# A change to a kernel

A Trainium2 kernel in raw Bass. Each change is traced through the code before it is run; then its result is given, and at the end why.

## The inputs

From the reference program:

~~~python
D_MODEL = 1024
BATCH = 1
SEQ = 128
DEPTH = 1
DEC_BATCH = 1
DEC_SEQ = 512
PAST_LEN = 128
GRID_W = 64
RMS_EPS = 1e-6
S5_WIDTH = D_MODEL // 2
S5_GROUP = 16
S5_GROUPS = S5_WIDTH // S5_GROUP
S5_STATE = 64
HG_HEADS = 4
HG_DK = 128
HG_DV = (D_MODEL // 2) // HG_HEADS
HG_WIDTH = HG_HEADS * HG_DV
HG_KW = HG_HEADS * HG_DK
HG_CHUNK = 64
N_EXPERTS = 16
N_GROUPS = 4
EXPERTS_PER_GROUP = N_EXPERTS // N_GROUPS
TOP_K = 2
D_FF = D_MODEL
MOE_BLOCK = 128
IN_COLS = S5_WIDTH + 3 * HG_KW + 2 * HG_WIDTH + 2 * D_MODEL
IN_SPLITS = (S5_WIDTH, S5_WIDTH + HG_KW, S5_WIDTH + 2 * HG_KW, S5_WIDTH + 3 * HG_KW,
             S5_WIDTH + 3 * HG_KW + HG_WIDTH, S5_WIDTH + 3 * HG_KW + 2 * HG_WIDTH,
             S5_WIDTH + 3 * HG_KW + 2 * HG_WIDTH + D_MODEL)
kernel_name = 'hybrid_s5_hgrn2_moe_diffusion_step'
~~~

The reference program's inputs, by name, type and shape:

~~~text
x_prompt: float32 [1, 128, 1024]
x_sample: float32 [1, 512, 1024]
state_s5_re: float32 [1, 1, 2, 32, 64]
state_s5_im: float32 [1, 1, 2, 32, 64]
state_hg: float32 [1, 1, 2, 4, 128, 128]
c: float32 [1, 1024]
c_ctx: float32 [1024]
w_ada: float32 [1, 1024, 6144]
b_ada: float32 [1, 6144]
norm1_w: float32 [1, 1024]
norm2_w: float32 [1, 1024]
w_in: float32 [1, 1024, 5120]
s5_lam_re: float32 [1, 2, 32, 64]
s5_lam_im: float32 [1, 2, 32, 64]
s5_log_step: float32 [1, 2, 32]
s5_b_re: float32 [1, 32, 64, 16]
s5_b_im: float32 [1, 32, 64, 16]
s5_c_re: float32 [1, 32, 16, 64]
s5_c_im: float32 [1, 32, 16, 64]
s5_d: float32 [1, 32, 16]
s5_w_glu: float32 [1, 512, 512]
s5_b_glu: float32 [1, 512]
hg_lb_logits: float32 [1, 2, 512]
hg_norm_w: float32 [1, 512]
w_br_s5: float32 [1, 512, 1024]
w_br_hg: float32 [1, 512, 1024]
w_out: float32 [1, 1024, 1024]
router_w: float32 [1024, 16]
router_b: float32 [16]
moe_w_gate: float32 [1, 16, 1024, 1024]
moe_w_up: float32 [1, 16, 1024, 1024]
moe_w_down: float32 [1, 16, 1024, 1024]
norm_f_w: float32 [1024]
~~~

## The kernel

This version passes the check below. Parts that the changes do not touch are left out, as marked.

~~~python
import numpy as np
import concourse.bass as bass
from concourse import mybir
from contextlib import ExitStack
F32 = mybir.dt.float32
I32 = mybir.dt.int32
U8 = mybir.dt.uint8
ALU = mybir.AluOpType
ACT = mybir.ActivationFunctionType
AX = mybir.AxisListType
P = 128
D = 1024
KD = D // P
SAMPLE = 512
# ... lines 15 to 17 left out
CH = TOK // P
SCH = SAMPLE // P
EPS = 1e-6
BLK = 8
NB = TOK // BLK
SB = SAMPLE // BLK
PB = PROMPT // BLK
GROUPS, STATE, GC = 32, 64, 16
# ... lines 26 to 30 left out
HEADS = 4
LEVELS = 7
TINY = 2.0 ** -60
EXPERTS, EGROUPS, EPG = 16, 4, 4
MB = 64
OVER = (2 * TOK - EXPERTS) // MB
NBLK = EXPERTS + OVER
X_ROWS = (NBLK + 2) * MB
Y_ROWS = NBLK * MB
DFF = 1024
KF = DFF // P
# ... lines 42 to 48 left out
K_STEP = 10
SMALL = {}
_at = 0
# ... lines 52 to 58 stand in the diff
CONST = {"ident": (0, 128), "ones": (128, 128), "before": (256, 128), "reset_f": (384, 640), "reset_b": (1024, 640),
         "lower": (1664, 16), "eps": (1680, 1), "select": (1682, 2)}
CONST_COLS = 1696
def hybrid_step(nc, x_t, x_rows, pos_rows, small, const, masks, stream, w_out, norm_f, hg_state, router_w,
                w_gate, w_up, w_down, y_rows, s5_new, hg_new):
    ctx = ExitStack()
    with ctx:
        def sem(name):
            return ctx.enter_context(nc.semaphore(name))
        base = nc.sbuf_base
        base = (base + 63) // 64 * 64
        def at(name, offset, shape, dt=F32):
            return nc.alloc_sbuf_tensor_at(name, shape, dt, offset=base + offset)
# ... lines 72 to 101 left out
        ring0 = top[0]
# ... lines 103 to 150 left out
        diag = at("row_diag", qs0 + 33280, [P, 2, 512])
        a2_row = at("scale2_row", pool0, [P, 2, D])
        b2_row = at("shift2_row", pool0 + 8192, [P, 2, D])
        wo = at("w_out_sb", pool0 + 30720, [P, KD, D])
        xp = at("x_and_pos", pool0 + 63488, [P, 2, 2, D])
        x2 = at("x2", small_end, [P, CH, D])
# ... lines 157 to 168 stand in the diff
        ada_rows2 = [at(f"ada_rows2_{i}", pool0 + 51200 + 2048 * i, [P, GRP * P]) for i in range(3)]
        ada_rows2 += [ada_rows, ada_rows2[0]]
        rt = at("router_tiles", gone, [P, 24, CH * EXPERTS])
        rcmp = at("router_compare", gone + 24 * 320, [P, 2, CH * EXPERTS * EPG])
        rint = at("router_ints", gone + 24 * 320 + 2560, [P, 80], I32)
        rms2 = at("row_rms", gone + 24 * 320 + 2560 + 320, [P, 8 * CH])
        rw = at("router_w_sb", gone + 24 * 320 + 2560 + 512, [P, KD, EXPERTS])
        assert gone + 24 * 320 + 2560 + 512 + 512 <= small_end
        w_slot = [at(f"expert_w{s}", end - (s + 1) * 4096, [P, KD, P]) for s in range(3 * KF)]
        x_blk = at("x_block", qs0, [P, D])
        x_blk_t = at("x_block_t", qs0 + 4096, [P, KD, MB])
        act_t = at("act_t", qs0 + 8192, [P, KF, MB])
        y_blk = at("y_block", qs0 + 12288, [P, 512])
# ... lines 182 to 185 left out
        ps = ctx.enter_context(nc.psum_tensor("ps", [P, 8, 512], F32))
# ... lines 187 to 192 left out
        def bank(job):
            return ps[:, 6 + job % 2, :]
        u_dram = nc.dram_tensor("u_scratch", [4, P, BLK, NB], F32, kind="Internal").ap()
        g_dram = nc.dram_tensor("g_scratch", [GROUPS, GC, BLK, NB], F32, kind="Internal").ap()
        x_sorted = nc.dram_tensor("x_sorted", [X_ROWS, D], F32, kind="Internal").ap()
# ... lines 198 to 211 left out
        x_scattered = sem("x_scattered")
        gu_in = [sem(f"gu_in{s}") for s in range(KF)]
        dn_in = [sem(f"dn_in{s}") for s in range(KF)]
        route_ready = sem("route_ready")
# ... lines 216 to 222 left out
        act_took = sem("act_took")
        u_stored = sem("u_stored")
        u_loaded = sem("u_loaded")
        zeroed = sem("zeroed")
# ... lines 227 to 237 left out
        x_blk_in = sem("x_blk_in")
        y_copied = sem("y_copied")
        y_free = sem("y_free")
        xt_done = sem("xt_done")
        y_stored = sem("y_stored")
# ... lines 243 to 248 stand in the diff
        step_ready = sem("step_ready")
        lb_sub = sem("lb_sub")
        lb_exp = sem("lb_exp")
# ... lines 252 to 262 left out
        for_dve = sem("for_dve")
        node_ready = sem("node_ready")
        dve_took = sem("dve_took")
# ... lines 266 to 269 left out
        xt_copied = sem("xt_copied")
# ... lines 271 to 293 left out
        for name, count in (("ada1a", 3), ("ss1", 1), ("ada1b", 1), ("u", 4), ("v", 5), ("gt", 8), ("x", 8), ("ff", 4), ("fb_a", 2),
                            ("y", 4), ("fb_b", 2), ("q_a", 2), ("glu", 4), ("q_b", 2), ("ada2", 5), ("kt", 10), ("fill", 8), ("head", 9), ("gate", 12), ("h2t", 10)):
            A[name] = n
            n += count
# ... lines 298 to 304 stand in the diff
            a, m = SMALL[name]
            return sm[:, a:a + m]
        def con(name):
            a, m = CONST[name]
            return cst[:, a:a + m]
        def bc(ap, axis, m):
            shape = list(ap.shape)
            return ap.unsqueeze(axis).broadcast_to(tuple(shape[:axis] + [m] + shape[axis:]))
        ident, ones = con("ident"), con("ones")
        TOTAL, DEST = NBLK, NBLK + 1
        START = DEST + 2 * CH
        EXPERT = START + EXPERTS
        IN_MERGE = 12
        H2_JOBS = "T0 T1 L0 T2 L1 T3 L2 T4 L3 L4".split()
        def h2_job(kind, c):
            return A["h2t"] + H2_JOBS.index(kind + str(c))
# ... lines 321 to 326 left out
            return A["head"] + HEAD_JOBS.index(f"G{n}") if n < 4 else A["gate"] + n - 4
        def squares_job(c):
            return A["head"] + HEAD_JOBS.index(f"S{c}")
# ... lines 330 to 336 stand in the diff
            return A["fill"] + 2 * i
        def g_job(i):
            return A["fill"] + 2 * i + 1
        def node_job(s, c):
            return V["node"] + s * CH + c + min(4, (s + 1) // 3)
# ... lines 342 to 347 left out
        def _(sp):
            sp.dma_start(sm[:, :], small).then_inc(small_in, 16)
            sp.dma_start(x_tt[:, :, :], x_t).then_inc(x_in, 16)
            for s in range(RING):
                sp.dma_start(ring[:, s, :, :], stream[s, :, :, :]).then_inc(tile_in[s], 16)
                if s == 1:
                    sp.dma_start(cst[:, :], const).then_inc(const_in, 16)
            sp.dma_start(mask_f[:, :, :], masks).then_inc(masks_in, 16)
            with sp.Fori(1, TILES // RING) as i:
                for s in range(RING):
                    sp.wait_ge(tile_used, i * RING + (s - RING + 1))
                    sp.dma_start(ring[:, s, :, :], stream[bass.ds(i * RING + s, 1), :, :, :]
                                 .rearrange("a p k c -> p (a k) c")).then_inc(tile_in[s], 16)
            for t in range(TILES // RING * RING, TILES):
                sp.wait_ge(tile_used, t - RING + 1)
                sp.dma_start(ring[:, t % RING, :, :], stream[t, :, :, :]).then_inc(tile_in[t % RING], 16)
            sp.wait_ge(y_hg_ready, CH)
            sp.dma_start(wo[:, :, :], w_out).then_inc(wo_in, 16)
            sp.wait_ge(hg_out, 32)
            for c in range(2):
                sp.dma_start(xp[:, c, 0, :], x_rows[c, :, :]).then_inc(xp_in[c], 16)
                sp.dma_start(xp[:, c, 1, :], pos_rows[c, :, :]).then_inc(xp_in[c], 16)
            sp.wait_ge(tile_used, TILES)
            sp.dma_start(nf_row[:, :], norm_f[0:1, :].partition_broadcast(P)).then_inc(norm_f_in, 16)
            for c in range(2, CH):
                sp.wait_ge(x2_ready, c - 1)
                sp.dma_start(xp[:, c % 2, 0, :], x_rows[c, :, :]).then_inc(xp_in[c % 2], 16)
                if c < SCH:
                    sp.dma_start(xp[:, c % 2, 1, :], pos_rows[c, :, :]).then_inc(xp_in[c % 2], 16)
            sp.wait_ge(h2_ready, CH)
# ... lines 378 to 387 stand in the diff
                b = sp.value_load(rint[0:1, bass.ds(n + START, 1)], min_val=0, max_val=NBLK)
                e = sp.value_load(rint[0:1, bass.ds(n + EXPERT, 1)], min_val=0, max_val=EXPERTS - 1)
                for f in range(KF):
                    sp.wait_ge(gu_done, b * KF + (f + 1))
                    sp.dma_start(w_slot[3 * f][:, :, :], w_gate[bass.ds(e, 1), f, :, :, :]
                                 .rearrange("a p k c -> p (a k) c")).then_inc(gu_in[f], 16)
                    sp.dma_start(w_slot[3 * f + 1][:, :, :], w_up[bass.ds(e, 1), f, :, :, :]
                                 .rearrange("a p k c -> p (a k) c")).then_inc(gu_in[f], 16)
                for f in range(KF):
                    sp.wait_ge(down_done, b * KF + (f + 1))
                    sp.dma_start(w_slot[3 * f + 2][:, :, :], w_down[bass.ds(e, 1), f, :, :, :]
                                 .rearrange("a p k c -> p (a k) c")).then_inc(dn_in[f], 16)
            for c in range(CH):
                sp.wait_ge(fin_ready, c + 1)
                sp.dma_start(y_rows[c, :, :], fin[c][:, :]).then_inc(out_done, 16)
            sp.wait_ge(out_done, 16 * CH)
            sp.wait_ge(s5_out, 16)
# ... lines 405 to 412 left out
        ZEROED = 16 * ((X_ROWS + P - 1) // P + (OVER * MB + P - 1) // P - 2)
        @block.gpsimd
        def _(pool):
            steps = [0]
            def done(ins):
                steps[0] += 1
                ins.then_inc(pool_step, 1)
                pool.wait_ge(pool_step, steps[0])
# ... lines 421 to 423 left out
            pool.wait_ge(act_took, A["u"] + 4)
# ... lines 425 to 431 left out
            for r in range(0, X_ROWS, P):
                n = min(P, X_ROWS - r)
                pool.dma_start(x_sorted[r:r + n, :].rearrange("r (h d) -> r h d", h=2), bc(zero[0:n, :], 1, 2))\
                    .then_inc(zeroed, 16)
            for r in range(EXPERTS * MB, Y_ROWS, P):
                n = min(P, Y_ROWS - r)
                pool.dma_start(y_sorted[r:r + n, :].rearrange("r (h d) -> r h d", h=2), bc(zero[0:n, :], 1, 2))\
                    .then_inc(zeroed if r < Y_ROWS - 2 * P else y_stored, 16)
            pool.wait_ge(zeroed, ZEROED)
# ... lines 441 to 445 left out
            pool.wait_ge(act_took, A["y"] + 4)
# ... lines 447 to 461 left out
            pool.wait_ge(zeroed, ZEROED)
            pool.wait_ge(dest_ready, 1)
            pool.wait_ge(h2_ready, CH)
            for c in range(CH):
                for j in range(2):
                    pool.indirect_dma_start(out=x_sorted, out_offset=bass.IndirectOffsetOnAxis(ap=dest(c, j), axis=0),
                                            in_=h2[:, c, :], in_offset=None).then_inc(x_scattered, 16)
            pool.wait_ge(route_ready, 1)
            pool.sem_inc(y_copied, 1)
            blocks = pool.value_load(rint[0:1, TOTAL:TOTAL + 1], min_val=EXPERTS, max_val=NBLK)
            with pool.Fori(0, NBLK) as i:
                with pool.If(i < blocks):
# ... lines 474 to 476 left out
                    for half in range(2):
                        pool.dma_start(y_sorted[bass.ds(i * MB, MB), 512 * half:512 * half + 512],
                                       y_blk[MB * half:MB * half + MB, :]).then_inc(y_stored, 16)
                pool.nop()
            pool.wait_ge(y_stored, blocks * 32 + 32)
# ... lines 482 to 489 left out
        def _(act):
# ... lines 491 to 495 left out
            nc.scalar.activation(lt[:, 2, :], par("log_step"), ACT.Exp).then_inc(step_ready, 1)
            act.wait_ge(lb_sub, 1)
            nc.scalar.activation(lb[:, :], lb[:, :], ACT.Exp).then_inc(lb_exp, 1)
            def take(job, out, func, src=None, **kw):
                act.wait_ge(for_act, job + 1)
                nc.scalar.activation(out, pair(job) if src is None else src, func, **kw).then_inc(act_took, 1)
# ... lines 502 to 523 left out
            for m in range(4):
# ... lines 525 to 528 left out
                last.then_inc(act_took, 1)
# ... lines 530 to 532 left out
            for n in range(8):
                d, ri, half = n // 4, n // 2 % 2, n % 2
# ... lines 535 to 537 left out
            for n in range(8):
                d, ri, half = n // 4, n // 2 % 2, n % 2
                job = A["x"] + n
                c0 = d * 32 + ri * PAIRS + 8 * half
                src = pair(job).rearrange("p a (i b) -> p a i b", b=NB)
# ... lines 543 to 546 left out
                nc.scalar.activation(xh[:, SB + 1:NB + 1, c0:c0 + 8].rearrange("p s (a i) -> p a i s", a=2), two,
                                     ACT.Copy).then_inc(act_took, 1)
# ... lines 549 to 593 left out
            for n in range(10):
                d, c = divmod(n, CH)
                if n == CH:
                    act.wait_ge(for_dve, V["kv"] + 4)
                job = A["kt"] + n
                take(job, kd_t[:, c, :, :].rearrange("p h d -> p (h d)"), ACT.Copy, pair_flat(job)[:, 0, :])
            for n in range(len(STEPS)):
                exp_in_place(3 + n)
                if n % 3 == 1 and n < 12:
                    i = n // 3
                    act.wait_ge(for_dve, (V["ada2"] if i == 0 else end_job(i - 1)) + 1)
# ... lines 605 to 610 left out
            act.wait_ge(act_took, g_job(3) + 1)
            nc.scalar.activation(g_hg[:, :, :], g_hg[:, :, :], ACT.Silu).then_inc(g_ready, 1)
            def square_o(c):
                act.wait_ge(for_dve, V["o"] + c + 1)
                nc.scalar.activation(o_sq[:, c % 2, :, :], bank(V["o"] + c).rearrange("p (h t) -> p h t", h=HEADS),
                                     ACT.Square).then_inc(osq_ready, 1)
            def rstd_o(*chunks):
                for c in chunks:
                    if c >= 2:
                        act.wait_ge(dve_took, V["o"] + c - 1)
# ... lines 621 to 623 left out
                for c in chunks:
                    act.wait_ge(act_took, squares_job(c) + 1)
# ... lines 626 to 642 left out
            for n in range(4, 2 * KD):
                act.wait_ge(dve_took, br_job(n - 4, 1) + 1)
# ... lines 645 to 652 left out
            def take_h2(c):
                job = h2_job("T", c)
                act.wait_ge(for_act, job + 1)
                nc.scalar.activation(h2_t[c][:, :, :].rearrange("p (a k) t -> p a k t", a=2),
                                     pair_flat(job).rearrange("p a (k t) -> p a k t", t=P), ACT.Copy)\
                    .then_inc(act_took, 1)
# ... lines 659 to 672 left out
            take_logit(2)
            take_h2(4)
            take_logit(3)
# ... lines 676 to 692 stand in the diff
                        act.wait_ge(gu_done, i * KF + f + 1)
                        nc.scalar.activation(silu[:, f % 2, :], ps[:, f % 2, 0:MB], ACT.Silu).then_inc(silu_ready, 1)
                    act.wait_ge(xt_done, i + 2)
# ... lines 696 to 702 stand in the diff
                    .then_inc(fss_sum, 1)
                act.wait_ge(fss_sum, c + 1)
                nc.scalar.activation(rms2[:, 24 + c:25 + c], rms2[:, 16 + c:17 + c], ACT.Sqrt, scale=1.0 / D, bias=eps)\
                    .then_inc(fss_ready, 1)
        @block.vector
        def _(dve):
# ... lines 709 to 715 left out
            def done(ins):
                note(ins)
                settle()
            def took(ins, job):
                ins.then_inc(dve_took, 1)
                dve.wait_ge(dve_took, job + 1)
            def pos_add():
                xs = x_tt[:, :, 0:SAMPLE].rearrange("p k (r c) -> p k r c", c=64)
                row = bc(par("pos_row").rearrange("p (k r) -> p k r", r=8), 3, 64)
# ... lines 725 to 729 left out
            def norm2(c):
# ... lines 731 to 735 left out
                vec.tensor_tensor(h2[:, c, :], h2[:, c, :], b2_row[:, cv, :], ALU.add).then_inc(h2_ready, 1)
# ... lines 737 to 745 left out
            vec.tensor_tensor(lb[:, :], par("lb_logits"), par("lb_logits"), ALU.subtract).then_inc(lb_sub, 1)
# ... lines 747 to 815 left out
            def vectors(job, j0, count):
                dve.wait_ge(for_dve, job + 1)
                bias = bc(par("b_ada")[:, j0:j0 + count], 2, 2)
                src = bank(job)[:, 0:2 * count].rearrange("p (j v) -> p j v", v=2)
                took(vec.tensor_tensor(mod[:, j0:j0 + count, :], src, bias, ALU.add), job)
            dve.wait_ge(act_took, A["ss1"] + 1)
# ... lines 822 to 851 left out
            def take_kernels():
                for n in range(4):
                    job = V["k"] + n
                    dve.wait_ge(for_dve, job + 1)
                    src = bank(job).rearrange("p (j d c) -> p j d c", j=2, d=2)
# ... lines 857 to 883 left out
            dve.wait_ge(act_took, A["x"] + 8)
# ... lines 885 to 923 left out
            dve.wait_ge(act_took, A["ff"] + 4)
# ... lines 925 to 928 left out
            dve.wait_ge(act_took, fb_job(3) + 1)
# ... lines 930 to 933 left out
            for m in range(4):
                dve.wait_ge(act_took, A["glu"] + m + 1)
                out = y_s5[:, m, :].rearrange("p (b t) -> p t b", t=BLK)
                src = g_t[:, m, :].rearrange("p (t b) -> p t b", t=BLK)
                gate = sig_glu[:, :, :].rearrange("p a n -> p (a n)").rearrange("p (t b) -> p t b", t=BLK)
                vec.tensor_tensor(out, src, gate, ALU.mult).then_inc(glu_used, 1)
# ... lines 940 to 952 left out
            dve.wait_ge(act_took, q_job(3) + 1)
# ... lines 954 to 957 left out
            for n in range(8):
# ... lines 959 to 961 left out
                dve.wait_ge(for_dve, job + 1)
                src = bank(job).rearrange("p (h v) -> p h v", h=HEADS)
                if c == SCH:
                    last = vec.tensor_copy(st[:, d, SCH, :, :], src)
                else:
                    to = c + 1 if d == 0 else c - 1
# ... lines 968 to 974 left out
            def take_diag():
                for c in range(CH):
                    job = V["diag"] + c
                    dve.wait_ge(for_dve, job + 1)
                    took(vec.tensor_tensor(att[:, c, :, :], bank(job).rearrange("p (h t) -> p h t", h=HEADS),
                                           bc(ident, 1, HEADS), ALU.mult), job)
            def take_nodes(s):
                d, l = STEPS[s]
                dve.wait_ge(mask_ready, 1)
                half = (P // 2) >> l
# ... lines 985 to 987 left out
                for c in range(CH):
                    job = node_job(s, c)
                    dve.wait_ge(for_dve, job + 1)
                    of = mask[:, d * LEVELS + l, :].rearrange("p (n w c) -> p n w c", w=2, c=half)[:, :, side, :]
                    vec.copy_predicated(queries(att[:, c, :, :].rearrange("p h t -> p (h t)")), bc(of, 1, HEADS),
                                        queries(bank(job))).then_inc(dve_took, 1)
# ... lines 994 to 997 left out
            for s, (d, l) in enumerate(STEPS):
                half = (P // 2) >> l
# ... lines 1000 to 1026 left out
            dve.wait_ge(dve_took, V["o"])
# ... lines 1028 to 1037 left out
            for c in range(CH):
                job = V["o"] + c
                dve.wait_ge(rstd_ready, c + 1)
                dve.wait_ge(for_dve, job + 1)
                took(vec.tensor_tensor(o_sb[:, :, :], bank(job).rearrange("p (h t) -> p h t", h=HEADS),
                                       orms[:, c % 2, :, :], ALU.mult), job)
                for h in range(HEADS):
                    last = vec.scalar_tensor_tensor(y_hg[:, h, c * P:(c + 1) * P], o_sb[:, h, :],
                                                    par("hg_norm")[:, h:h + 1], g_hg[:, h, c * P:(c + 1) * P],
                                                    ALU.mult, ALU.mult)
                last.then_inc(y_hg_ready, 1)
                dve.wait_ge(y_hg_ready, c + 1)
            ROWS = ((g1_row, mod[:, 16:24, :]), (a2_row, scale2[:, :, :]), (b2_row, mod[:, 24:32, :]),
# ... lines 1051 to 1058 stand in the diff
                dve.wait_ge(for_dve, job + 1)
                took(vec.tensor_copy(ROWS[n // 4][0][:, n // 2 % 2, 512 * (n % 2):512 * (n % 2) + 512], bank(job)), job)
            make_diag(0)
            for m in range(KD):
                for w in range(2):
                    dve.wait_ge(act_took, gate_job(2 * m + w) + 1)
                    for a in range(2):
                        job = br_job(2 * m + w, a)
                        dve.wait_ge(for_dve, job + 1)
                        out = mtmp[:, a, :] if w == 0 else merged[:, m, a * HALF:(a + 1) * HALF]
                        took(vec.tensor_tensor(out, bank(job)[:, 0:HALF], gates[:, m % 2, w, a, :], ALU.mult), job)
                    n = 2 * m + w
                    if n < IN_MERGE:
# ... lines 1072 to 1077 stand in the diff
            for c in range(CH):
                cv = 0 if c < SCH else 1
                dve.wait_ge(xp_in[c % 2], 32 * (c // 2) + (32 if c < SCH else 16))
# ... lines 1081 to 1091 stand in the diff
            N_SC, N_SEL, N_RANK, N_GS, N_GR, N_M, N_W, N_D5, N_POS, N_CAR, N_CNT, N_OV, N_INC, N_OB, N_START, \
                N_AFTER, N_ROW, N_T1, N_T2, N_A, N_B = range(21)
            cmp1 = rcmp[:, 0, :].rearrange("p (g j k) -> p g j k", j=EPG, k=EPG)
# ... lines 1095 to 1124 left out
            dve.wait_ge(for_dve, job + 1)
            pre = bank(job)
            note(vec.tensor_copy(rt[:, N_T2, :], pre[:, 80:160]))
            took(vec.tensor_copy(rt[:, N_POS, :], pre[:, 0:80]), job)
            settle()
            for c in range(1, CH):
                if c == 1:
                    done(vec.tensor_copy(tile3(N_CAR)[:, 1, :], tile3(N_T2)[:, 0, :]))
                else:
                    done(vec.tensor_tensor(tile3(N_CAR)[:, c, :], tile3(N_CAR)[:, c - 1, :], tile3(N_T2)[:, c - 1, :],
# ... lines 1135 to 1140 stand in the diff
            done(vec.tensor_scalar(ov, cnt, 1.0 / MB, None, ALU.mult))
            done(vec.tensor_tensor(over, bc(ov, 2, more), bc(par("count")[:, 1:1 + more], 1, EXPERTS), ALU.is_gt))
            done(vec.tensor_reduce(ov, over, AX.X, ALU.add))
            place, key, turn = (rt[:, N_GR, 20 + 16 * j:36 + 16 * j] for j in range(3))
            ids = par("count")[:, 0:EXPERTS]
            sq1, sq2 = (rcmp[:, j, 0:EXPERTS * EXPERTS].rearrange("p (e o) -> p e o", e=EXPERTS) for j in range(2))
            done(vec.scalar_tensor_tensor(key, cnt, float(EXPERTS), ids, ALU.mult, ALU.add))
            done(vec.memset(key[:, 0:1], -1.0))
            done(vec.tensor_tensor(sq1, bc(key, 2, EXPERTS), bc(key, 1, EXPERTS), ALU.is_gt))
# ... lines 1150 to 1170 left out
            vec.tensor_copy(rint[:, DEST:DEST + 2 * CH], rt[:, N_D5, 0:10]).then_inc(dest_ready, 1)
            own = bc(par("count")[:, 0:NBLK], 2, EXPERTS)
            r1 = rcmp[:, :, :].rearrange("p a n -> p (a n)")[:, 0:NBLK * EXPERTS].rearrange("p (j e) -> p j e", j=NBLK)
            done(vec.tensor_tensor(r1, own, bc(after, 1, NBLK), ALU.is_ge))
            done(vec.tensor_reduce(rt[:, N_T1, 0:NBLK], r1, AX.X, ALU.add))
            note(vec.tensor_copy(rint[:, 0:NBLK], rt[:, N_T1, 0:NBLK]))
            done(vec.tensor_tensor(sq2, bc(ids, 2, EXPERTS), bc(place, 1, EXPERTS), ALU.is_equal))
            done(vec.tensor_tensor(sq1, sq2, bc(start, 1, EXPERTS), ALU.mult))
            note(vec.tensor_reduce(turn, sq1, AX.X, ALU.add))
            done(vec.tensor_tensor(sq2, sq2, bc(ids, 1, EXPERTS), ALU.mult))
            done(vec.tensor_reduce(key, sq2, AX.X, ALU.add))
            done(vec.tensor_reduce(ob[:, 0:1], after, AX.X, ALU.max))
            note(vec.tensor_copy(rint[:, TOTAL:TOTAL + 1], ob[:, 0:1]))
# ... lines 1184 to 1194 stand in the diff
            with dve.Fori(0, NBLK) as i:
                with dve.If(i < blocks):
                    for f in range(KF):
                        dve.wait_ge(silu_ready, i * KF + f + 1)
                        vec.tensor_tensor(act_t[:, f, :], silu[:, f % 2, :], ps[:, 2 + f % 2, 0:MB], ALU.mult)\
# ... lines 1200 to 1202 left out
                    vec.tensor_copy(y_blk[:, :], ps[:, 4, :]).then_inc(y_copied, 1)
# ... lines 1204 to 1215 left out
        def _(pe):
            mm = nc.tensor.matmul
            def act_bank(job):
                if job >= 3:
                    pe.wait_ge(act_took, job - 2)
            def dve_bank(job):
                if job >= 2:
                    pe.wait_ge(dve_took, job - 1)
# ... lines 1224 to 1257 left out
            def ada(job, t0, count):
                act_bank(job)
                for j in range(count):
                    w = tile(t0 + j)
                    for k in range(KD):
                        rows = slice(32 * (k % 4), 32 * (k % 4) + 32)
# ... lines 1264 to 1269 left out
            def select(job, raw, rows, j0, count):
                pe.wait_ge(act_took, raw + 1)
# ... lines 1272 to 1281 left out
            def outputs(c):
# ... lines 1283 to 1291 left out
                last.then_inc(for_dve, 1)
# ... lines 1293 to 1313 left out
            last.then_inc(for_dve, 1)
# ... lines 1315 to 1330 left out
            for n in range(8):
                d, ri, half = n // 4, n // 2 % 2, n % 2
# ... lines 1333 to 1340 left out
            pe.wait_ge(act_took, A["gt"] + 8)
            for n in range(8):
                d, ri, half = n // 4, n // 2 % 2, n % 2
# ... lines 1344 to 1353 left out
            for n in range(4):
# ... lines 1355 to 1357 left out
                for jj in range(2):
                    j = 4 * (n // 2) + 2 * jj + g2
                    rows = slice(g2 * STATE, (g2 + 1) * STATE)
# ... lines 1361 to 1370 left out
                last.then_inc(for_dve, 1)
# ... lines 1372 to 1377 left out
            for n in range(4):
# ... lines 1379 to 1386 left out
                for i in range(4):
                    pr = 4 * n + i
                    for ri in range(2):
                        for d in range(2):
                            col = d * 32 + ri * PAIRS + pr
                            for lo, hi in ((0, NB),) if d == 0 else ((0, SB), (SB, NB)):
                                for g2 in range(2):
                                    rows = slice(g2 * STATE, (g2 + 1) * STATE)
# ... lines 1395 to 1430 left out
            select(V["ada2"], A["ada2"] + 4, ada_rows2[4], 4 * GRP, ADA_MID - 4 * GRP).then_inc(for_dve, 1)
            for d in range(2):
# ... lines 1433 to 1442 left out
                pe.wait_ge(act_took, A["kt"] + (d + 1) * CH)
                for n, c in enumerate((0, 1, 2, SCH) if d == 0 else (3, 2, 1, SCH)):
# ... lines 1445 to 1449 left out
                    last.then_inc(for_dve, 1)
            pe.wait_ge(diag_ready, 1)
            for c in range(CH):
# ... lines 1453 to 1457 left out
                last.then_inc(for_dve, 1)
            for s in range(len(STEPS)):
                pe.wait_ge(node_ready, s + 1)
                x = node_x[s % 2]
                for c in range(CH):
# ... lines 1463 to 1469 left out
                    last.then_inc(for_dve, 1)
                i = s // 3
                if i < 4:
# ... lines 1473 to 1477 left out
                    if s % 3 == 1:
                        dve_bank(end_job(i))
                        select(end_job(i), raw3_job(i), ada_rows, 0, end_tiles(i)).then_inc(for_dve, 1)
# ... lines 1481 to 1498 left out
            head_squares(4)
            gate(3, (1,))
            def spread(n):
# ... lines 1502 to 1508 stand in the diff
                    if m >= 2:
                        gate(2 * m + w)
                    if m == 0 and w == 1:
                        pe.wait_ge(y_hg_ready, CH)
                    br = tile(T_MERGE + 3 * m + 1)
                    y = y_s5 if w == 0 else y_hg
                    for a in range(2):
                        job = br_job(2 * m + w, a)
# ... lines 1517 to 1522 left out
                        last.then_inc(for_dve, 1)
# ... lines 1524 to 1526 left out
            pe.wait_ge(for_dve, br_job(15, 1) + 1)
# ... lines 1528 to 1536 left out
            def logits(c):
                job = h2_job("L", c)
                act_bank(job)
                pe.wait_ge(act_took, h2_job("T", c) + 1)
                for k in range(KD):
                    last = mm(pair_flat(job)[:, 0, 0:EXPERTS], h2_t[c][:, k, :], rw[:, k, :], start=(k == 0),
                              stop=(k == KD - 1))
                last.then_inc(for_act, 1)
            pe.wait_ge(rw_in, 16)
            pe.wait_ge(wo_in, 16)
# ... lines 1547 to 1559 stand in the diff
                    logits(0)
            turn_h2(2)
            logits(1)
            turn_h2(3)
# ... lines 1564 to 1566 left out
            logits(4)
            pe.wait_ge(sel_ready, 1)
            job = V["prefix"]
# ... lines 1570 to 1587 stand in the diff
                    pe.wait_ge(xt_copied, i + 1)
                    def down(f):
                        pe.wait_ge(prod_ready, i * KF + f + 1)
# ... lines 1591 to 1593 left out
                        for half in range(2):
                            last = mm(ps[MB * half:MB * half + MB, 4, :], act_t[:, f, :],
                                      w_slot[3 * f + 2][:, 4 * half:4 * half + 4, :].rearrange("p k c -> p (k c)"),
                                      start=(f == 0), stop=(f == KF - 1))
                        last.then_inc(down_done, 1)
                    for f in range(KF):
                        pe.wait_ge(gu_in[f], e * 32 + 32)
                        if f >= 2:
                            pe.wait_ge(prod_ready, i * KF + f - 1)
                        for w in range(2):
                            for k in range(KD):
                                for g in range(2):
                                    cols = slice(64 * g, 64 * g + 64)
                                    last = mm(ps[cols, 2 * w + f % 2, 0:MB], w_slot[3 * f + w][:, k, cols],
                                              x_blk_t[:, k, :], start=(k == 0), stop=(k == KD - 1))
# ... lines 1609 to 1615 stand in the diff
                pe.nop()
            pe.wait_ge(w_diag_ready, 1)
            for c in range(CH):
# ... lines 1619 to 1621 left out
                for half in range(2):
                    for j in range(2):
                        last = mm(ps[:, 2 * (c % 2) + half, :], w_diag[:, CH * j + c, :],
                                  got[2 * c + j][:, 512 * half:512 * half + 512], start=(j == 0), stop=(j == 1))
# ... lines 1626 to 1629 left out
def _constants():
# ... lines 1631 to 1643 left out
    for l in range(LEVELS):
        half = (P // 2) >> l
# ... lines 1646 to 1649 left out
def _positions():
# ... lines 1651 to 1655 left out
        return np.concatenate([np.sin(ang), np.cos(ang)], axis=-1).astype(np.float32)
    row, col = embed(SAMPLE // grid_w), embed(grid_w)
    full = np.concatenate([np.repeat(row, grid_w, axis=0), np.tile(col, (SAMPLE // grid_w, 1))], axis=-1)
    return row, col, full
def kernel(**inputs):
# ... lines 1661 to 1664 left out
    row, col, full = _positions()
# ... lines 1666 to 1671 left out
    def fill(name, x):
        at, n = SMALL[name]
        small[:, at:at + n] = x
# ... lines 1675 to 1686 left out
    fill("b_ada", a["b_ada"][0].reshape(48, P).T)
    fill("norm1", a["norm1_w"][0].reshape(KD, P).T)
    fill("norm2", a["norm2_w"][0].reshape(KD, P).T)
    fill("lb_logits", a["hg_lb_logits"][0].reshape(8, P).T)
    fill("hg_norm", a["hg_norm_w"][0].reshape(4, P).T)
    fill("b_glu", a["s5_b_glu"][0].reshape(4, P).T)
    sd = np.zeros((4, 32, 8), np.float32)
    sd[:, :GC, :] = a["s5_d"][0].reshape(4, 4, 2, GC).transpose(1, 3, 0, 2).reshape(4, GC, 8)
    fill("s5_d", sd.reshape(P, 8))
    fill("router_b", a["router_b"][None, :])
# ... lines 1697 to 1703 stand in the diff
    glu = glu.reshape(2, 2, P, 4, P).transpose(0, 2, 1, 3, 4).reshape(2, P, KD, P)
    br = np.concatenate([_tiles(a["w_br_s5"][0], KD), _tiles(a["w_br_hg"][0], KD)], axis=2)
    merge = np.stack([w_in[24:32], br, w_in[32:40]], axis=1).reshape(3 * KD, P, KD, P)
    fill_in = [x for i in range(4) for x in (ada[16 + ADA_MID + GRP * i:16 + ADA_MID + GRP * i + GRP], w_in[20 + i:21 + i])]
    stream = np.concatenate([ada[0:16], w_in[0:4], w_in[16:20], w_in[8:16], w_in[4:6], glu, w_in[6:8],
                             ada[16:16 + ADA_MID]] + fill_in + [merge], axis=0)
    def expert_cols(w):
        return np.ascontiguousarray(w.reshape(EXPERTS, KD, P, KF, P).transpose(0, 3, 2, 1, 4))
# ... lines 1712 to 1743 left out
~~~

## The check

Each version is built for the chip and then run in the instruction-level simulator with its race detector on. The run must end, and the outputs must be finite and agree with the reference within bounds. A version can fail by a data race, a semaphore race, a deadlock, NaN or inf, wrong values, a read of memory that it has not written, or a refusal by the build. The simulator fills memory that was never written with NaN and refuses most reads of bytes that still belong to an earlier tile.

## Change 1, to the kernel above

~~~diff
--- before.py
+++ after.py
@@ -52,7 +52,7 @@
 for _name, _n in (("lam_re", 32), ("lam_im", 32), ("log_step", 32), ("b_re", 256), ("b_im", 256), ("c_re", 256),
                   ("c_im", 256), ("h0", 64), ("cvec", 16), ("b_ada", 48), ("norm1", 8), ("norm2", 8),
                   ("lb_logits", 8), ("hg_norm", 4), ("b_glu", 4), ("s5_d", 8), ("router_b", 16),
-                  ("pos_row", 32), ("pos_col", 256), ("id16", 16), ("count", 48)):
+                  ("pos_row", 32), ("pos_col", 256), ("id16", 16), ("count", 64)):
     SMALL[_name] = (_at, _n)
     _at += _n
 SMALL_COLS = _at
@@ -157,12 +157,12 @@
         g2_row = at("gate2_row", ring0, [P, 2, D])
         nf_row = at("norm_f_row", ring0 + 8192, [P, D])
         g1_row = at("gate1_row", gone, [P, 2, D])
-        diag2 = at("row_diag2", ring0 + 12288, [P, 2, 512])
         h2 = at("h2", qs0 + 20480, [P, CH, D])
         h2_t = [at(f"h2_t{c}", ring0 + 12288 + 4096 * c if c < 3 else pool0 + 16384 + 4096 * (c - 3), [P, KD, P])
                 for c in range(CH)]
         zero = at("zero", end, [P, 512])
         w_diag = at("weight_diag", ring0 + 16384, [P, 2 * CH, P])
+        pick = at("first_tokens", ring0 + 21504, [P, CH, MB])
         ada_rows = at("ada_rows", end, [P, GRP * P])
         assert base + end + 2048 <= nc.sbuf_usable_end
         ada_rows1 = [at(f"ada_rows1_{i}", pool0 + 2048 * i, [P, GRP * P]) for i in range(4)]
@@ -243,6 +243,9 @@
         blocks_done = sem("blocks_done")
         got_in = [sem(f"got_in{s}") for s in range(CH)]
         w_diag_ready = sem("w_diag_ready")
+        pick_ready = sem("pick_ready")
+        picked = sem("picked")
+        pick_copied = sem("pick_copied")
         summed = sem("summed")
         sum_took = sem("sum_took")
         c_ready = sem("c_ready")
@@ -298,7 +301,7 @@
         n = 0
         V = {}
         for name, count in (("ada1", 1), ("k", 4), ("ada2", 1), ("kv", 8), ("diag", 5), ("node", 14 * CH + 4), ("o", 5),
-                            ("br", 44), ("wo", 10), ("prefix", 1), ("row", 4)):
+                            ("br", 44), ("wo", 14), ("prefix", 1)):
             V[name] = n
             n += count
         def par(name):
@@ -330,7 +333,9 @@
         def br_job(q, a):
             return V["br"] + 2 * q + min(q, IN_MERGE) + a
         def row_job(n):
-            return br_job(n, 2) if n < IN_MERGE else V["row"] + n - IN_MERGE
+            return br_job(n, 2) if n < IN_MERGE else V["wo"] + (2, 3, 6, 7)[n - IN_MERGE]
+        def wo_job(n):
+            return V["wo"] + n + 2 * min(2, n // 2)
         STEPS = [(d, l) for d in range(2) for l in range(LEVELS)]
         RAW1 = (A["ada1a"], A["ada1a"] + 1, A["ada1a"] + 2, A["ada1b"])
         def raw3_job(i):
@@ -378,10 +383,12 @@
             for f in range(KF):
                 if f == 5:
                     sp.wait_ge(act_took, h2_job("L", CH - 1) + 1)
+                sp.dma_start(w_slot[3 * f][:, :, :], w_gate[0, f, :, :, :]).then_inc(gu_in[f], 16)
+                sp.dma_start(w_slot[3 * f + 1][:, :, :], w_up[0, f, :, :, :]).then_inc(gu_in[f], 16)
                 if f == KF - 1:
                     sp.wait_ge(x_scattered, 16 * 2 * CH)
-                sp.dma_start(w_slot[3 * f][:, :, :], w_gate[0, f, :, :, :]).then_inc(gu_in[f], 16)
-                sp.dma_start(w_slot[3 * f + 1][:, :, :], w_up[0, f, :, :, :]).then_inc(gu_in[f], 16)
+                    sp.wait_ge(xt_done, 1)
+                    sp.dma_start(x_blk[0:MB, :], x_sorted[MB:2 * MB, :]).then_inc(x_blk_in, 16)
                 sp.dma_start(w_slot[3 * f + 2][:, :, :], w_down[0, f, :, :, :]).then_inc(dn_in[f], 16)
             sp.wait_ge(route_ready, 1)
             with sp.Fori(1, EXPERTS) as n:
@@ -676,17 +683,16 @@
             take_logit(4)
             act.wait_ge(act_took, h2_job("L", CH - 1) + 1)
             nc.scalar.activation(rt[:, 0, :], rt[:, 0, :], ACT.Sigmoid).then_inc(logit_in, 1)
-            act.wait_ge(route_ready, 1)
-            blocks = act.value_load(rint[0:1, TOTAL:TOTAL + 1], min_val=EXPERTS, max_val=NBLK)
             def copy_x():
                 nc.scalar.activation(x_blk_t[:, :, :].rearrange("p k t -> p (k t)"), ps[:, 6, :], ACT.Copy)\
                     .then_inc(xt_copied, 1)
-            act.wait_ge(x_scattered, 16 * 2 * CH)
-            act.wait_ge(zeroed, ZEROED)
-            act.dma_start(x_blk[0:MB, :], x_sorted[0:MB, :]).then_inc(x_blk_in, 16)
+            act.wait_ge(picked, 1)
+            nc.scalar.activation(y_blk[:, :], ps[:, 5, :], ACT.Copy).then_inc(pick_copied, 1)
             act.wait_ge(xt_done, 1)
-            copy_x()
-            act.dma_start(x_blk[0:MB, :], x_sorted[MB:2 * MB, :]).then_inc(x_blk_in, 16)
+            nc.scalar.activation(x_blk_t[:, :, :].rearrange("p (a k) t -> p a (k t)", a=2), ps[:, 6:8, 0:4 * MB],
+                                 ACT.Copy).then_inc(xt_copied, 1)
+            act.wait_ge(route_ready, 1)
+            blocks = act.value_load(rint[0:1, TOTAL:TOTAL + 1], min_val=EXPERTS, max_val=NBLK)
             with act.Fori(0, NBLK) as i:
                 with act.If(i < blocks):
                     for f in range(KF):
@@ -696,7 +702,7 @@
                     copy_x()
                     act.dma_start(x_blk[0:MB, :], x_sorted[bass.ds(i * MB + 2 * MB, MB), :]).then_inc(x_blk_in, 16)
                 act.nop()
-            act.wait_ge(x_blk_in, blocks * 16 + 32)
+            act.wait_ge(x_blk_in, blocks * 16 + 16)
             for c in range(CH):
                 act.wait_ge(x3_ready, c + 1)
                 nc.scalar.activation(fsq[:, :], fin[c][:, :], ACT.Square, accum_out=rms2[:, 16 + c:17 + c])\
@@ -1051,8 +1057,7 @@
                     (g2_row, mod[:, 40:48, :]))
             def make_diag(n):
                 src = ROWS[n // 4][1][:, 4 * (n % 2):4 * (n % 2) + 4, n // 2 % 2]
-                to = diag if n < IN_MERGE else diag2
-                vec.tensor_tensor(to[:, n % 2, :].rearrange("p (k t) -> p k t", k=4), bc(ident, 1, 4), bc(src, 2, P),
+                vec.tensor_tensor(diag[:, n % 2, :].rearrange("p (k t) -> p k t", k=4), bc(ident, 1, 4), bc(src, 2, P),
                                   ALU.mult).then_inc(row_diag, 1)
             def take_row(n):
                 job = row_job(n)
@@ -1072,6 +1077,9 @@
                         take_row(n)
                         if n + 1 < IN_MERGE:
                             make_diag(n + 1)
+                    if n == 14:
+                        make_diag(IN_MERGE)
+                        make_diag(IN_MERGE + 1)
                 vec.tensor_tensor(merged[:, m, :], merged[:, m, :], mtmp[:, :, :].rearrange("p a t -> p (a t)"),
                                   ALU.add).then_inc(merged_ready, 1)
                 dve.wait_ge(merged_ready, m + 1)
@@ -1081,11 +1089,16 @@
                 if c < SCH:
                     done(vec.tensor_tensor(xp[:, c % 2, 0, :], xp[:, c % 2, 0, :], xp[:, c % 2, 1, :], ALU.add))
                 for half in range(2):
-                    job = V["wo"] + 2 * c + half
+                    job = wo_job(2 * c + half)
                     cols = slice(512 * half, 512 * half + 512)
                     dve.wait_ge(for_dve, job + 1)
                     took(vec.tensor_tensor(x2[:, c, cols], bank(job), g1_row[:, cv, cols], ALU.mult), job)
                 vec.tensor_tensor(x2[:, c, :], x2[:, c, :], xp[:, c % 2, 0, :], ALU.add).then_inc(x2_ready, 1)
+                if c < 2:
+                    for n in range(IN_MERGE + 2 * c, IN_MERGE + 2 * c + 2):
+                        take_row(n)
+                        if n + 2 < 16:
+                            make_diag(n + 2)
                 norm2(c)
             def tile3(n, m=EXPERTS):
                 return rt[:, n, 0:CH * m].rearrange("p (c e) -> p c e", c=CH)
@@ -1135,6 +1148,10 @@
                                            ALU.add))
             note(vec.tensor_tensor(rt[:, N_CNT, 0:16], tile3(N_CAR)[:, CH - 1, :], tile3(N_T2)[:, CH - 1, :], ALU.add))
             done(vec.tensor_tensor(tile3(N_POS)[:, 1:, :], tile3(N_POS)[:, 1:, :], tile3(N_CAR)[:, 1:, :], ALU.add))
+            done(vec.tensor_scalar(rt[:, N_D5, 10:15], tile3(N_M)[:, :, 0], -float(MB), float(MB), ALU.mult, ALU.add))
+            done(vec.tensor_tensor(rt[:, N_D5, 10:15], rt[:, N_D5, 10:15], tile3(N_POS)[:, :, 0], ALU.add))
+            vec.tensor_tensor(pick[:, :, :], bc(par("count")[:, 0:MB], 1, CH), bc(rt[:, N_D5, 10:15], 2, MB),
+                              ALU.is_equal).then_inc(pick_ready, 1)
             cnt, ov, inc, ob, start, after = (rt[:, n, 0:16] for n in (N_CNT, N_OV, N_INC, N_OB, N_START, N_AFTER))
             more = TOK // MB - 1
             over = rcmp[:, 0, 0:EXPERTS * more].rearrange("p (e j) -> p e j", e=EXPERTS)
@@ -1184,11 +1201,6 @@
             note(vec.tensor_copy(rint[:, EXPERT:EXPERT + EXPERTS], key))
             done(vec.tensor_scalar(rint[:, START:START + EXPERTS], turn, -1.0, None, ALU.add))
             vec.nop().then_inc(route_ready, 1)
-            make_diag(IN_MERGE)
-            for n in range(IN_MERGE, 16):
-                if n + 1 < 16:
-                    make_diag(n + 1)
-                take_row(n)
             vec.tensor_tensor(w_diag[:, :, :], bc(ident, 1, 2 * CH), bc(rt[:, N_GS, 20:30], 2, P), ALU.mult)\
                 .then_inc(w_diag_ready, 1)
             blocks = dve.value_load(rint[0:1, TOTAL:TOTAL + 1], min_val=EXPERTS, max_val=NBLK)
@@ -1502,7 +1514,7 @@
                 job = row_job(n)
                 pe.wait_ge(row_diag, n + 1)
                 dve_bank(job)
-                mm(bank(job), ones, (diag if n < IN_MERGE else diag2)[:, n % 2, :], start=True, stop=True).then_inc(for_dve, 1)
+                mm(bank(job), ones, diag[:, n % 2, :], start=True, stop=True).then_inc(for_dve, 1)
             pe.wait_ge(y_s5_ready, 1)
             for m in range(KD):
                 for w in range(2):
@@ -1547,13 +1559,16 @@
             pe.wait_ge(merged_ready, KD)
             for c in range(CH):
                 for half in range(2):
-                    job = V["wo"] + 2 * c + half
+                    job = wo_job(2 * c + half)
                     dve_bank(job)
                     for k in range(KD):
                         last = mm(bank(job), merged[:, k, c * P:(c + 1) * P], wo[:, k, 512 * half:512 * half + 512],
                                   start=(k == 0), stop=(k == KD - 1))
                     last.then_inc(for_dve, 1)
-                if c == 2:
+                if c < 2:
+                    spread(IN_MERGE + 2 * c)
+                    spread(IN_MERGE + 2 * c + 1)
+                elif c == 2:
                     turn_h2(0)
                 elif c == 3:
                     turn_h2(1)
@@ -1570,18 +1585,28 @@
             dve_bank(job)
             mm(bank(job)[:, 0:80], con("before"), rt[:, 5, :], start=True, stop=True)
             mm(bank(job)[:, 80:160], ones, rt[:, 5, :], start=True, stop=True).then_inc(for_dve, 1)
-            for n in range(IN_MERGE, 16):
-                spread(n)
+            pe.wait_ge(pick_ready, 1)
+            pe.wait_ge(dve_took, V["prefix"])
+            pe.wait_ge(act_took, h2_job("L", CH - 1) + 1)
+            pe.wait_ge(dve_took, V["prefix"] + 1)
+            for c in range(CH):
+                for half in range(2):
+                    last = mm(ps[MB * half:MB * half + MB, 5, :], pick[:, c, :], h2[:, c, 512 * half:512 * half + 512],
+                              start=(c == 0), stop=(c == CH - 1))
+            last.then_inc(picked, 1)
+            pe.wait_ge(pick_copied, 1)
+            for k in range(KD):
+                rows = slice(MB * (k // 4), MB * (k // 4) + MB)
+                last = nc.tensor.transpose(ps[:, 6 + k // 4, k % 4 * MB:(k % 4 + 1) * MB], y_blk[rows, k % 4 * P:k % 4 * P + P],
+                                           ident[rows, rows])
+            last.then_inc(xt_done, 1)
             pe.wait_ge(route_ready, 1)
-            pe.wait_ge(dve_took, row_job(15) + 1)
             blocks = pe.value_load(rint[0:1, TOTAL:TOTAL + 1], min_val=EXPERTS, max_val=NBLK)
             def transpose_x():
                 for k in range(KD):
                     last = nc.tensor.transpose(ps[:, 6, k * MB:(k + 1) * MB], x_blk[0:MB, k * P:(k + 1) * P],
                                                ident[0:MB, 0:MB])
                 last.then_inc(xt_done, 1)
-            pe.wait_ge(x_blk_in, 16)
-            transpose_x()
             with pe.Fori(0, NBLK) as i:
                 with pe.If(i < blocks):
                     e = pe.value_load(rint[0:1, bass.ds(i, 1)], min_val=0, max_val=EXPERTS - 1)
@@ -1609,7 +1634,7 @@
                         last.then_inc(gu_done, 1)
                     for f in range(KF):
                         if f == KF // 2:
-                            pe.wait_ge(x_blk_in, i * 16 + 32)
+                            pe.wait_ge(x_blk_in, i * 16 + 16)
                         down(f)
                         if f == KF // 2:
                             transpose_x()
@@ -1697,7 +1722,7 @@
     fill("pos_row", row.T.reshape(4, P, 8).transpose(1, 0, 2).reshape(P, 32))
     fill("pos_col", col.T.reshape(4, P, 64).transpose(1, 0, 2).reshape(P, 256))
     fill("id16", np.tile(np.concatenate([np.eye(GC), np.zeros((GC, GC))]), (4, 1)))
-    fill("count", np.arange(48)[None, :])
+    fill("count", np.arange(64)[None, :])
     ada = _tiles(a["w_ada"][0], 48)
     w_in = _tiles(a["w_in"][0], 40)
     glu = _tiles(a["s5_w_glu"][0], 4)
~~~

### Trace

1. Hunks in order.
- `count` grows 48 to 64 columns; host fill `np.arange(64)`.
- `diag2` removed; new `pick` [P, 5, 64] fp32 at `ring0 + 21504`.
- New semaphores `pick_ready`, `picked`, `pick_copied`.
- V table: `wo` 14 jobs, `row` gone; `row_job` for n = 12..15, new `wo_job`.
- SP: gate/up loads for f = 7 move ahead of the `x_scattered` wait; SP loads block 1 into `x_blk` after `xt_done >= 1`.
- ACT: copies `ps[:, 5, :]` to `y_blk`, copies banks 6:8 to `x_blk_t`; two DMAs and the `x_scattered`/`zeroed` waits go; final `x_blk_in` count drops by 16.
- DVE: `make_diag` always writes `diag`; diags 12, 13 at n == 14; rows 12..15 taken inside the wo loop; `pick` built from `N_M`, `N_POS`; the late row block goes.
- PE: `spread` 12..15 inside the wo loop; pick matmuls into bank 5; transposes of `y_blk` into banks 6 and 7; loop wait `i * 16 + 16`.

2. Job numbers. With W = `V["wo"]`, `wo_job(n)` for n = 0..9 gives offsets 0, 1, 4, 5, 8, 9, 10, 11, 12, 13. Rows take 2, 3, 6, 7. All 14 are used once. PE issues wo0, wo1, spread 12, 13, wo2, wo3, spread 14, 15, then 8..13, and DVE takes them in that order. `prefix` is W + 14. Banks alternate 6/7 under `dve_bank`.

3. Is `diag` overwritten while PE reads it? `make_diag(12)` and `(13)` come at n = 14, after `take_row(10)` and `take_row(11)`, which waited on `for_dve` for those spreads. `make_diag(14)` follows `take_row(12)` in slot 0, `make_diag(15)` follows `take_row(13)` in slot 1. `row_diag` counts 13, 14, 15, 16 against `pe.wait_ge(row_diag, n + 1)`. No cycle: spread 14 needs only `take_row(12)`, and spread 12 precedes it on PE. `diag` is at qs0+33280..37376, inside `h2` chunk 3 (qs0+32768..36864) and chunk 4. `norm2(3)` runs after `take_row(15)` at c = 1, so the last read is ordered ahead.

4. `g2_row` at ring0..+8192 is now written at c = 0 and c = 1. Are ring reads over? `take_row(12)` waits `for_dve >= W + 3`, posted by a matmul issued after all merge matmuls. The Trainium skill, TensorE: Matmul & The Clock Gate, states that matmuls end in program order, so those reads are finished.

5. Where does `pick` lie? 5 × 64 × 4 = 1280 bytes: ring0+21504..22784. `w_diag` is 16384..21504, adjacent. `h2_t[2]` is ring0+20480..24576, so `pick` overlaps it. The last reader is `logits(2)`. DVE writes `pick` after `for_dve >= prefix + 1`, from a matmul issued after `logits(4)`. Ordered. The `w_slot` tiles descend from `end`, whose value is left out, so overlap with `pick` cannot be computed; the SP wait `xt_done >= 1` covers only `w_slot[23]`, and it implies the pick matmuls are done.

6. Values. `rt[:, N_D5, 10:15]` = 64 − 64·M + POS for expert 0. Selected tokens give their position, unselected ones 64 or more, which match no count 0..63. `N_M` is 5, the `rt[:, 5, :]` the prefix matmul reads. `N_POS` is complete through `done`. Rows beyond the count come out zero, as the zeroed `x_sorted` rows were. `done(vec.memset(key[:, 0:1], -1.0))` gives expert 0 the lowest key and SP preloads `w_gate[0]`, consistent with block 0 being expert 0's first 64 tokens. The lines computing `start` are left out.

7. Pick matmuls. lhsT [128, 64], rhs [128, 512], output 64 partitions at 0 or 64 of bank 5, 512 fp32. Two groups interleave in one bank, each with `start=(c == 0)`. The Trainium skill, PSUM — Partial Sum Buffer, states that a first matmul clears bits only on the quadrants it writes; quadrants 0-1 and 2-3 are independent. Bank 5 may belong to an ACT pair; `pe.wait_ge(act_took, h2_job("L", CH - 1) + 1)` orders those reads. `h2` is complete, since T4 preceded L4.

8. `y_blk` (qs0+12288..14336): ACT writes all 128 partitions after `picked >= 1`. PE reads after `pick_copied >= 1`. DVE's first loop write comes after `silu_ready`, which follows `gu_done`, `xt_copied >= 1` and `xt_done >= 1`. What occupied those bytes earlier is left out; ACT has seen L4 and, through `picked`, DVE's wo takes.

9. Transposes. k = 0..3: rows 0:64, bank 6, columns 0..256. k = 4..7: rows 64:128, bank 7, `ident[64:128, 64:128]`. Feature k·128 for k = 5 is half 1, column 128: `y_blk[64:128, 128:256]`, correct. Both operands start at partition 64, and the two row tiles write different banks, which is what the skill's warning on row tiles requires. The prefix bank's two DVE reads precede: `took` increments after `note` on a FIFO queue, and PE waits `dve_took >= prefix + 1`. Whether the first read is seen as complete: `pick_ready` follows `settle()`, which closes it.

10. ACT copy: `ps[:, 6:8, 0:256]` to `x_blk_t` as [P, 2, 256]; k = 4a + k', matching. All read columns were written. The next PE write to bank 6, `transpose_x` at i = 0, follows `xt_copied >= 1`.

11. `x_blk_in`. SP's load gives 16. Trip i = 0: PE waits 16, transposes block 1, `xt_done` = 2; ACT waits `i + 2` = 2, copies, loads block 2, count 32. Trip 1 waits 32. Last trip i = blocks − 1 issues the load that brings 16·blocks + 16, ACT's final wait. One DMA in flight at a time, because ACT's first load follows `xt_done >= 2`, which follows the full 16. The highest block read is blocks + 1, inside `X_ROWS`.

12. Removed waits. ACT lost `x_scattered` and `zeroed`. Its first `x_sorted` read follows `xt_done >= 2`, hence `x_blk_in >= 16`, hence SP's `x_scattered >= 160`. Pool waits `zeroed >= ZEROED` before scattering, so zeroing is ordered too. PE lost the `row_job(15)` wait; prefix + 1 exceeds it.

13. Moved gate/up loads, f = 7: `w_slot[21]`, `[22]` at end − 94208..end − 86016 now wait only on `h2_ready` and L4. Did the old `x_scattered` wait guard `h2` under them? `h2` is read later by the scatter and the pick matmuls. The offsets of `end` and `qs0` are left out. The wait stays ahead of `w_slot[23]`, the lowest slot, and gains `xt_done`, which covers the new `h2` reads. Overlap with slots 21/22 cannot be shown.

14. Deadlock? `down(7)` needs `w_down[0, 7]`, issued after `xt_done >= 1`, which depends on `pick_ready`, not on SP. The scatter needs `dest_ready`, posted by DVE without further PE work. No cycle.

15. Weighing. No printed line gives a certain fault. Possible ones rest on unseen offsets: slots 21/22 or earlier slots over `h2` or `pick`. The riskiest new access is SP's `w_slot[23]` load and `x_blk` load beside the pick matmuls, closed by `sp.wait_ge(xt_done, 1)` and the `x_scattered` wait. The forecast is a pass, with a data race as the remaining risk.

Verdict before the run: it passes the check (chance of passing: 66 in 100).

### Result

The version passed the check. It also gave the right result on a Trainium2 chip.

## Why change 1 passed

A near version failed with a data race:

~~~text
PsumBankConflict: PSUM bank conflict (core 0): PE WRITE(ps) and the earlier PE WRITE(ps) both use PSUM bank 6, partitions 0-31, and nothing orders them: the earlier instruction is PE instruction #2509 and engine PE is only synchronized with PE instructions through #2505. PSUM collision: two Tensor Engine matmuls from different row tiles (stationary operands at SBUF partitions 0 and 64, tiling mode 64x128) write the same PSUM bank quadrant (partitions 0-127 and 0-127) without ordering. The PE array runs different row tiles of one tiling mode concurrently; on trn2 this is NRT error 1004 (PSUM_COLLISION) at 4 or more fp32 columns per matmul and silently wrong sums at 1-2 columns.
[cut]
~~~

From that version to this one:

~~~diff
--- before.py
+++ after.py
@@ -690,5 +690,6 @@
             nc.scalar.activation(y_blk[:, :], ps[:, 5, :], ACT.Copy).then_inc(pick_copied, 1)
             act.wait_ge(xt_done, 1)
-            copy_x()
+            nc.scalar.activation(x_blk_t[:, :, :].rearrange("p (a k) t -> p a (k t)", a=2), ps[:, 6:8, 0:4 * MB],
+                                 ACT.Copy).then_inc(xt_copied, 1)
             act.wait_ge(route_ready, 1)
             blocks = act.value_load(rint[0:1, TOTAL:TOTAL + 1], min_val=EXPERTS, max_val=NBLK)
@@ -1588,4 +1589,5 @@
             pe.wait_ge(dve_took, V["prefix"])
             pe.wait_ge(act_took, h2_job("L", CH - 1) + 1)
+            pe.wait_ge(dve_took, V["prefix"] + 1)
             for c in range(CH):
                 for half in range(2):
@@ -1596,5 +1598,5 @@
             for k in range(KD):
                 rows = slice(MB * (k // 4), MB * (k // 4) + MB)
-                last = nc.tensor.transpose(ps[:, 6, k * MB:(k + 1) * MB], y_blk[rows, k % 4 * P:k % 4 * P + P],
+                last = nc.tensor.transpose(ps[:, 6 + k // 4, k % 4 * MB:(k % 4 + 1) * MB], y_blk[rows, k % 4 * P:k % 4 * P + P],
                                            ident[rows, rows])
             last.then_inc(xt_done, 1)
~~~

The fragile place is the new loop of eight transposes of `y_blk`. For k = 0..3 `rows` is 0:64, for k = 4..7 it is 64:128: two row tiles of the PE array.

The near version wrote all eight to `ps[:, 6, k * MB:(k + 1) * MB]`. The message reports two PE writes to bank 6, #2509 and a later one, from operands at SBUF partitions 0 and 64, with nothing ordering them; in the printed lines these are a transpose of rows 0:64 and a transpose of rows 64:128. The rule stands in the message and in the Trainium skill, PSUM — Partial Sum Buffer: different row tiles of one tiling mode may not write one bank quadrant at the same time, and software must keep them apart.

`ps[:, 6 + k // 4, k % 4 * MB:(k % 4 + 1) * MB]` gives each row tile its own bank, columns 0..256. ACT then reads `ps[:, 6:8, 0:4 * MB]` in place of `copy_x()`, so k = 4a + k' lands correctly in `x_blk_t`. The added `pe.wait_ge(dve_took, V["prefix"] + 1)` orders the prefix bank's last DVE read ahead of these writes; the near version lacked it, but its message names two PE writes, and no version with the split banks and without this wait is shown. `transpose_x` keeps bank 6 safely because every operand is `x_blk[0:MB, ...]`, one row tile.

The trace in hindsight. The forecast was right. Step 9 decided it: the two row tiles write banks 6 and 7, the point on which the near version failed; step 10 confirmed the matching read. Step 4 is true: spread 12 is job W + 2, so `for_dve >= W + 3` is right and the order holds. Step 3 is false in "spread 14 needs only `take_row(12)`": spread 14 is job W + 6, so `dve_bank` also waits for `dve_took >= W + 5`, DVE's take of `wo_job(2)`; that job precedes spread 14 on PE, so there is still no cycle. Steps 5, 6, 8 and 13 rested on left-out lines (`end`, `qs0`, `start`); step 13 inferred from where the wait was placed. The race-detector pass settles those overlaps of `w_slot[21]`, `[22]` and `pick` for this run, and the correct values settle step 6.

To carry over. When a change adds PE transposes or matmuls of one tiling mode whose operands start at different SBUF partitions (0 and 64), check that each row tile writes its own PSUM bank, or its own quadrants of one, or is ordered by a wait or an explicit drain, and that the earlier readers of any newly used bank are waited for.
